# A change to a kernel

A Trainium2 kernel in raw Bass. Each change is traced through the code before it is run; then its result is given, and at the end why.

## The inputs

From the reference program:

~~~python
D_MODEL = 1024
BATCH = 1
SEQ = 512
DEPTH = 1
DEC_BATCH = 8
DEC_SEQ = 4
PAST_LEN = 4096
PAGE_SIZE = 128
N_META = 16
D_CONF = D_MODEL
CONF_K = 31
D_INNER = 2 * D_MODEL
SSM_HEAD_DIM = 64
SSM_HEADS = D_INNER // SSM_HEAD_DIM
SSM_GROUPS = 8
SSM_STATE = 128
SSM_K = 4
CONV_DIM = D_INNER + 2 * SSM_GROUPS * SSM_STATE
SSD_CHUNK = 128
SSM_NORM_GROUPS = SSM_GROUPS
N_GATES = 2
N_IN = 2 * D_CONF + D_INNER + CONV_DIM + SSM_HEADS + N_GATES * D_MODEL
N_EXPERT_GROUPS = 4
EXPERTS_PER_GROUP = 8
N_EXPERTS = N_EXPERT_GROUPS * EXPERTS_PER_GROUP
TOP_K_INNER = 2
D_EXPERT = D_MODEL // 4
EPS = 1e-6
kernel_name = "hybrid_conformer_ssd_hmoe_step"
~~~

The reference program's inputs, by name, type and shape:

~~~text
x_prompt: float32 [1, 512, 1024]
x_sample: float32 [8, 4, 1024]
state_conf_conv: float32 [1, 8, 30, 1024]
state_ssm_conv: float32 [1, 8, 3, 4096]
state_ssm: float32 [1, 8, 32, 64, 128]
meta_tokens: float32 [16, 1024]
norm_mix_w: float32 [1, 1024]
w_in: float32 [1, 1024, 10272]
conf_dw_w: float32 [1, 31, 1024]
conf_dw_b: float32 [1, 1024]
conf_ln_g: float32 [1, 1024]
conf_ln_b: float32 [1, 1024]
conf_out_w: float32 [1, 1024, 1024]
conf_out_b: float32 [1, 1024]
ssm_conv_w: float32 [1, 4, 4096]
ssm_conv_b: float32 [1, 4096]
dt_bias: float32 [1, 32]
a_log: float32 [1, 32]
d_skip: float32 [1, 32]
ssm_norm_w: float32 [1, 2048]
ssm_out_w: float32 [1, 2048, 1024]
gate_b: float32 [1, 2048]
w_o: float32 [1, 1024, 1024]
norm_ffn_w: float32 [1, 1024]
router_group_w: float32 [1, 1024, 4]
router_group_b: float32 [1, 4]
router_expert_w: float32 [1, 1024, 32]
router_expert_b: float32 [1, 32]
exp_w1: float32 [1, 32, 1024, 256]
exp_w3: float32 [1, 32, 1024, 256]
exp_w2: float32 [1, 32, 256, 1024]
norm_final_w: float32 [1024]
~~~

## The kernel

This version passes the check below. Parts that the changes do not touch are left out, as marked.

~~~python
from contextlib import ExitStack, contextmanager
import concourse.bass as bass
from concourse import mybir
F32 = mybir.dt.float32
F32R = mybir.dt.float32r
U32 = mybir.dt.uint32
ALU = mybir.AluOpType
ACT = mybir.ActivationFunctionType
AX_X = mybir.AxisListType.X
P = 128
D = 1024
KD = D // P
NSAMP, TSAMP = 8, 4
META, SEQ = 16, 512
SAMP = NSAMP * TSAMP
PROMPT = META + SEQ
T = SAMP + PROMPT
CK, SK = 31, 4
G = 8
HG = 4
NH = G * HG
HD = 64
# ... lines 23 to 27 left out
ORDER = [1, 2, 3, 4, 5, 0]
TILES = [(0, SAMP + META)] + CHUNKS[2:]
W_GV, W_GG, W_Z, W_X, W_B, W_C = 0, D, 2 * D, 4 * D, 6 * D, 7 * D
# ... lines 31 to 37 left out
UO = 208
USPLIT = 512 - UO
RING = 2
DVE_STEPS = 59
TRAIL = 14
# ... lines 43 to 49 left out
    def link(self, ins):
        ins.then_inc(self.sem, 1)
        self.n += 1
        self.eng.wait_ge(self.sem, self.base + self.n)
# ... lines 54 to 68 left out
def trunk(nc, A, O, keep):
# ... lines 70 to 72 left out
    with ExitStack() as ctx:
        def sb(name, shape, dt=F32):
            return ctx.enter_context(nc.sbuf_tensor(name, shape, dt))
        sem = ctx.enter_context(semaphores(nc))
        xh, xl = sb("xh", [P, KD, T], F32R), sb("xl", [P, KD, T], F32R)
        wh, wl = sb("wh", [P, RING, KD, P], F32R), sb("wl", [P, RING, KD, P], F32R)
# ... lines 79 to 85 left out
        h0 = scr[:, 0:2048].rearrange("p (i b n) -> p i b n", i=2, b=NSAMP)
        h0T = scr[:, 2048:4096].rearrange("p (i b m) -> p i b m", i=2, b=NSAMP)
        Bblk = scr[0:SAMP, 4096:5120].rearrange("p (b n) -> p b n", b=NSAMP)
# ... lines 89 to 115 left out
        cv = sb("cv", [P, 4, T])
# ... lines 117 to 120 left out
        ybuf = sb("ybuf", [P, 2, T])
        zc = sb("zc", [P, 2, T])
        Ed = sb("Ed", [P, 2, T])
        ds0 = sb("ds0", [1, NH])
        dsrow = cv[0:1, :, :].rearrange("p q t -> p (q t)")[:, 0:DI]
# ... lines 126 to 132 left out
        Tt = sb("Tt", [P, 2, 2, P])
# ... lines 134 to 136 left out
        xtl = sb("xtl", [P, 2, HG, HD])
# ... lines 138 to 147 left out
        pS, pT, pC, pY = (ctx.enter_context(nc.psum_tensor(n, [P, 512], F32)) for n in ("pS", "pT", "pC", "pY"))
        turn = (pT, pS)
        s_x, s_crow, s_conf, s_ssm, s_wdt, s_dtb = map(
            sem, ("s_x", "s_crow", "s_conf", "s_ssm", "s_wdt", "s_dtb"))
        s_w = [sem(f"s_w{i}") for i in range(RING)]
# ... lines 153 to 161 left out
        s_gc, s_u, s_ufree, s_raw, s_st, s_conv, s_thx, s_cv = map(
            sem, ("s_gc", "s_u", "s_ufree", "s_raw", "s_st", "s_conv", "s_thx", "s_cv"))
        s_cum, s_cumt, s_dect, s_decw, s_dec, s_gcb, s_R = map(
            sem, ("s_cum", "s_cumt", "s_dect", "s_decw", "s_dec", "s_gcb", "s_R"))
        s_pe1, s_L, s_T, s_W, s_xtl, s_hTd, s_pe2, s_y = map(
            sem, ("s_pe1", "s_L", "s_T", "s_W", "s_xtl", "s_hTd", "s_pe2", "s_y"))
        s_ga, s_cconv, s_z, s_yz, s_sq2, s_rec, s_yn = map(
            sem, ("s_ga", "s_cconv", "s_z", "s_yz", "s_sq2", "s_rec", "s_yn"))
        s_h0t, s_h0tev, s_Bblk, s_hs, s_hnew = map(sem, ("s_h0t", "s_h0tev", "s_Bblk", "s_hs", "s_hnew"))
# ... lines 171 to 175 left out
        c_dve, c_act, c_pool = map(sem, ("c_dve", "c_act", "c_pool"))
        block = ctx.enter_context(nc.Block())
        def settled(eng):
            eng.sem_inc(s_settled, 1)
        def low_done(eng, g, k):
            eng.wait_ge(s_wld, BLOCKS * g + k + 1)
        def split_next(g, k):
            return (g, k + RING) if k + RING < BLOCKS else (g + 1, k + RING - BLOCKS)
        def multiplied(eng, g, k):
            eng.wait_ge(s_u, U_TILES * g + U_OF[k] + 2)
        def low(eng, k):
            return eng.tensor_tensor(wl[:, k % RING], ring[:, k % RING], wh[:, k % RING].bitcast(F32), ALU.subtract)
        @block.sync
        def _(sp):
            sp.dma_start(crow[0:CK, :], A["conf_dw_w"][0]).then_inc(s_crow, 16)
# ... lines 191 to 195 left out
            for i in range(2):
                dst = crow[R_X + 5 * i:R_X + 5 * i + 5, :].rearrange("r (g c) -> r g c", g=G)
                src = cw[:, 0:DI].rearrange("k (g i c) -> i k g c", i=2, g=G)[i]
                sp.dma_start(dst[0:SK], src).then_inc(s_crow, 16)
                src = cb[:, 0:DI].rearrange("k (g i c) -> i k g c", i=2, g=G)[i]
# ... lines 201 to 204 left out
                dst = crow[R_NW + i:R_NW + i + 1, :].rearrange("r (g c) -> r g c", g=G)
                src = A["ssm_norm_w"].rearrange("k (g i c) -> i k g c", i=2, g=G)[i]
# ... lines 207 to 209 left out
            def w_block(g, k):
                first = [W_X + 2 * P * g, W_X + 2 * P * g + P, W_B + P * g, W_C + P * g, W_GV + P * g,
                         W_GG + P * g, W_Z + 2 * P * g, W_Z + 2 * P * g + P, W_GATE + P * g,
                         W_GATE + D + P * g][k]
                src = w_in.rearrange("(k p) n -> p k n", p=P)[:, :, bass.ds(first, P)]
                sp.dma_start(ring[:, k % RING], src).then_inc(s_w[k % RING], 16)
# ... lines 216 to 218 left out
            for k in range(RING):
# ... lines 220 to 224 left out
            sp.dma_start(O["new_conf_sample"][0][:, 0:CK - 1 - TSAMP, :],
                         A["state_conf_conv"][0][:, TSAMP:CK - 1, :]).then_inc(s_st_conf, 16)
            def states_in(g):
# ... lines 228 to 230 left out
                for i in range(2):
                    sp.dma_start(h0[:, i], src[g, i]).then_inc(s_h0, 16)
            def decays_in(g):
                if isinstance(g, int) and g == 0:
                    sp.wait_ge(s_decw, 16)
                else:
                    sp.wait_ge(s_hnew, 4 * g + 1)
# ... lines 238 to 240 left out
                rows = keep["decay"][0].rearrange("(g h) t -> g (h t)", g=G)[g]
                sp.dma_start(stage[:, 0:HG * T], rows.partition_broadcast(P)).then_inc(s_dec, 16)
                for h in range(2):
                    for i in range(2):
                        rows = keep["decay"][1].rearrange("(g i h) t -> g i h t", g=G, i=2)[g, i, h]
                        sp.dma_start(Ed[HD * h:HD * h + HD, i, :], rows.partition_broadcast(HD)).then_inc(s_dec, 16)
            def results_out(g):
                sp.wait_ge(s_hnew, 4 * g + 4 + 1)
                dst = O["new_ssm_sample"][0].rearrange("b (g i h) p n -> g i (h p) b n", i=2, h=2)
                for i in range(2):
                    sp.dma_start(dst[g, i], h0[:, i]).then_inc(s_st_h, 16)
# ... lines 252 to 260 left out
                sp.dma_start(O["new_conf_prompt"][0, 0][:, bass.ds(P * g, P)],
                             pa_rows[0:CK - 1, :]).then_inc(s_st_pa, 16)
                sp.dma_start(O["new_ssm_prompt"][0, 0].rearrange("(g i h) p n -> g (h p) i n", i=2, h=2)[g],
                             hout[:, :, :]).then_inc(s_st_hp, 16)
                for r in range(TSAMP):
                    sp.dma_start(O["new_conf_sample"][0][:, CK - 1 - TSAMP + r, bass.ds(P * g, P)],
                                 pa_rows[CK - 1 + NSAMP * r:CK - 1 + NSAMP * r + NSAMP, :]).then_inc(s_st_pa, 16)
                sp.wait_ge(s_yn, 2 * g + 2 + 1)
# ... lines 269 to 273 left out
            def blocks(g, ks):
                for k in ks:
                    low_done(sp, *((g, k - RING) if k >= RING else (g - 1, k - RING + BLOCKS)))
                    settled(sp)
                    w_block(g, k)
            def group(g, last=False):
                blocks(g, range(RING, 5))
# ... lines 281 to 289 left out
                if not last:
                    blocks(g + 1, range(RING))
            group(0)
            with sp.Fori(0, G - 2) as g1:
                group(g1 + 1)
            group(G - 1, last=True)
# ... lines 296 to 299 left out
            results_out(G - 1)
            conv_out(G - 1)
            sp.wait_ge(s_wraw, 32)
            sp.wait_ge(s_st_h, 32 * G + 1)
            sp.wait_ge(s_ast, 16 * G + 1)
            sp.wait_ge(s_yst, 16 * G + 1)
            sp.wait_ge(s_st_pk, 96 * G + 1)
            sp.wait_ge(s_st_pa, 80 * G + 1)
            sp.wait_ge(s_st_hp, 16 * G + 1)
            sp.wait_ge(s_st_conf, 16)
        @block.gpsimd
        def _(pool):
            for started in (s_st_h, s_pe1, s_pe2, s_yn, s_u, s_g, s_cconv, s_conv, s_y, s_hs, s_T,
                            s_out, s_hnew, s_ufree, s_pk, s_xtl, s_W, s_L,
# ... lines 314 to 327 left out
            Ub3 = Ub[:, :].rearrange("k (b r) -> k b r", b=NSAMP)
            mask(Ub3, ALU.is_ge, 0, [[TSAMP, NSAMP], [1, TSAMP]], -1)
            mask(Ub3, ALU.is_ge, 0, [[-TSAMP, NSAMP], [0, TSAMP]], 1)
            SLb3 = SLb[:, :].rearrange("k (b r) -> k b r", b=NSAMP)
            mask(SLb3, ALU.is_gt, 0, [[-TSAMP, NSAMP], [-1, TSAMP]], 1)
            mask(SLb3, ALU.is_ge, TSAMP - 1, [[TSAMP, NSAMP], [0, TSAMP]], -1)
            mask(Bm[:, :], ALU.is_ge, 0, [[-TSAMP, NSAMP]], 1)
            mask(Bm[:, :], ALU.is_ge, TSAMP - 1, [[TSAMP, NSAMP]], -1)
# ... lines 336 to 339 left out
            pool.memset(a_p[:, 0:CK - 1], 0.0).then_inc(s_const, 1)
            pool.wait_ge(s_pro, 1)
            pool.wait_ge(s_te, 4)
            with pool.Fori(0, G) as g:
                pool.wait_ge(s_y, 6 * g + 1)
# ... lines 345 to 353 left out
                for q, m in enumerate((2 * g, 2 * g + 1, G * 2 + g, G * 3 + g)):
                    pool.tensor_copy(raw_s[:, q, 0:SK - 1, :],
                                     stS[:, m, :].rearrange("p (b r) -> p r b", b=NSAMP)).then_inc(s_sts, 1)
                pool.wait_ge(s_cconv, g + 1)
                pool.wait_ge(s_yn, 2 * g + 1)
                settled(pool)
                pool.tensor_copy(gc[:, 0:R_X], cs[:, g, 0:R_X]).then_inc(s_gcb, 1)
                pool.tensor_copy(a_s[:, :, 0:CK - 1],
                                 stC[:, g, :].rearrange("p (b r) -> p b r", b=NSAMP)).then_inc(s_stc, 1)
                for j in range(6):
                    ci = ORDER[j]
                    S = CHUNKS[ci][1]
                    t4 = tail[0:S, ci, bass.ds(HG * g, HG)].unsqueeze(2).broadcast_to([S, HG, HD])
                    pool.wait_ge(s_T, 6 * g + j + 2)
                    settled(pool)
                    pool.tensor_tensor(xtl[0:S, j % 2, :, :], xdt[0:S, j % 2, :, :], t4,
                                       ALU.mult).then_inc(s_xtl, 1)
                    if 0 < j < 5:
                        d4 = Dl[:, ci, bass.ds(HG * g, HG)].unsqueeze(2).broadcast_to([P, HG, HD])
                        pool.wait_ge(s_y, 6 * g + j + 1)
                        settled(pool)
                        pool.tensor_tensor(hTd[:, :, :], hT[:, :, :], d4, ALU.mult).then_inc(s_hTd, 1)
                    if j == 5:
                        pool.wait_ge(s_hs, 4 * g + 1)
                        settled(pool)
                        pool.tensor_tensor(Bblk, Tt[0:SAMP, 1, 0, :].unsqueeze(1).broadcast_to([SAMP, NSAMP, N]),
                                           Bm[:, :].unsqueeze(2).broadcast_to([SAMP, NSAMP, N]),
                                           ALU.mult).then_inc(s_Bblk, 1)
                    if j == 0:
# ... lines 383 to 385 left out
                        for q in range(4):
                            pool.tensor_copy(pk[:, q, 3:27].rearrange("p (b r) -> p b r", b=NSAMP),
                                             raw_s[:, q, TSAMP:TSAMP + 3, :].rearrange("p r b -> p b r")).then_inc(s_pk, 1)
                        pool.wait_ge(s_ga, 2 * g + 2)
                        settled(pool)
                        pool.tensor_copy(pa[:, 0:CK - 1], a_p[:, PROMPT:PROMPT + CK - 1]).then_inc(s_pk, 1)
                        pool.tensor_copy(pa[:, CK - 1:62].rearrange("p (r b) -> p b r", b=NSAMP),
                                         a_s[:, :, CK - 1:CK - 1 + TSAMP]).then_inc(s_pk, 1)
        def u_cols(i, a, b):
            return pu[i % 2][:, UO + a:UO + b]
        @block.scalar
        def _(act):
# ... lines 398 to 403 left out
            for t, (c, S) in enumerate(TILES):
                k.link(act.activation(ybuf[0:S, :, :].rearrange("p a b -> p (a b)")[:, 0:D], xin[0:S, t, :],
# ... lines 406 to 409 left out
            def split(g, k):
                act.wait_ge(s_w[k % RING], BLOCKS // RING * 16 * g + 16 * (k // RING + 1))
                act.activation(wh[:, k % RING].rearrange("p k m -> p (k m)"),
                               ring[:, k % RING].rearrange("p k m -> p (k m)"), ACT.Copy).then_inc(s_wh, 1)
            for n in range(2 * len(TILES)):
                (c, S), h = TILES[n // 2], n % 2
                act.wait_ge(s_xt, n + 1)
                act.activation(xh[:, 4 * h:4 * h + 4, c:c + S], xt[n % 2][:, :, 0:S], ACT.Copy).then_inc(s_xh, 1)
# ... lines 418 to 430 left out
            for out, bank, f, s in ((cums, pC, ACT.Copy, s_cum), (tail, pY, ACT.Exp, s_te)):
                for ci, S in ((0, SAMP), (1, META)):
                    act.activation(out[0:S, ci, :], bank[0:S, NH * ci:NH * ci + NH], f).then_inc(s, 1)
                act.activation(out[:, 2:6, :].rearrange("p c h -> p (c h)"), bank[:, full], f).then_inc(s, 1)
            act.activation(Dl[:, 1:6, :], pY[:, 7 * NH:12 * NH].rearrange("p (c h) -> p c h", c=5),
                           ACT.Exp).then_inc(s_te, 1)
            act.wait_ge(s_cumt, 1)
            for n, f in enumerate((ACT.Copy, ACT.Exp)):
# ... lines 439 to 442 left out
            def closing(g):
# ... lines 444 to 447 left out
                act.activation(pk_rows[:, :, :].rearrange("r q c -> r (q c)"), pC[0:27, :], ACT.Copy).then_inc(s_outev, 1)
                act.wait_ge(s_out, 2 * g + 2 + 1)
                act.activation(hout[:, :, :].rearrange("p i n -> p (i n)"), pY[:, 0:2 * P], ACT.Copy).then_inc(s_outev, 1)
                act.activation(pa_rows[:, :], pY[0:62, 2 * P:3 * P], ACT.Copy).then_inc(s_outev, 1)
                for r in range(2):
                    act.wait_ge(s_sum, 2 * g + r + 1)
                    act.activation(zc[:, 0, 280 * r:280 * r + 280], turn[r][:, 0:280], ACT.Sqrt,
                                   scale=1.0 / (2 * P), bias=eps[:, :]).then_inc(s_root, 1)
            def group(g, is_first=False, is_last=False):
                U0 = U_TILES * g
                def split_behind(k):
                    if k + RING < BLOCKS or not is_last:
                        multiplied(act, g, k)
                        split(*split_next(g, k))
                def evac(r):
                    act.wait_ge(s_u, U0 + r + 2)
                def raw(q):
                    split_behind(q)
                    evac(q)
                    if q == 0:
                        act.wait_ge(s_conv, 4 * g + 1)
                        act.wait_ge(s_pk, 7 * g + 1)
                        act.wait_ge(s_y, 6 * g + 1)
                        act.wait_ge(s_pe2, 6 * g + 1)
                        act.wait_ge(s_gc, 3 * g + 3)
                    act.activation(raw_p[:, q, SK - 1:], u_cols(q, SAMP, T), ACT.Copy)
                    r = R_X + 5 * q
                    act.activation(cv[:, q, SAMP:T], u_cols(q, SAMP, T), ACT.Identity, scale=gc[:, r + SK - 1:r + SK],
                                   bias=gc[:, r + SK:r + SK + 1]).then_inc(s_raw, 1)
                    act.activation(raw_s[:, q, SK - 1:, :], u_cols(q, 0, SAMP).rearrange("p (b r) -> p r b", b=NSAMP),
                                   ACT.Copy).then_inc(s_ufree, 1)
                def silu(q):
                    act.wait_ge(s_conv, 4 * g + q + 2)
                    if q < 2:
                        if not is_first:
# ... lines 483 to 485 left out
                    act.activation(th[:, q % 2, SAMP:T], cv[:, q, SAMP:T], ACT.Tanh).then_inc(s_thx, 1)
                def silu_s():
                    act.wait_ge(s_cvs, g + 1)
                    act.activation(ths[:, :, :], cv[:, :, 0:SAMP], ACT.Tanh).then_inc(s_ths, 1)
                raw(0)
                if not is_first:
# ... lines 492 to 502 left out
                act.wait_ge(s_yn, 2 * g + 1)
                act.activation(zc[:, 0, :], u_cols(0, 0, T), ACT.Copy, scale=0.5).then_inc(s_ufree, 1)
                split_behind(5)
                evac(5)
                act.activation(zc[:, 1, :], u_cols(1, 0, T), ACT.Tanh, scale=0.5).then_inc(s_ufree, 1)
                def decay(j):
                    ci = ORDER[j]
                    c, S = CHUNKS[ci]
# ... lines 511 to 514 left out
                    act.wait_ge(s_pe2, 6 * g + max(j, 1))
                    for h in range(HG):
                        last = act.activation(L[0:S, h, 0:S], cumB[0:S, h, c:c + S], ACT.Relu,
                                              bias=gcum[0:S, ci, h:h + 1], scale=-1.0)
# ... lines 519 to 521 left out
                def rows(j):
                    ci = ORDER[j]
                    S = CHUNKS[ci][1]
                    src, dst = turn[j % 2], Tt[:, j % 2]
# ... lines 526 to 528 left out
                    act.wait_ge(s_pe2, 6 * g + max(j, 1))
                    if j < 2:
                        act.wait_ge(s_hs, 4 * g + 1)
                    for h in range(HG):
                        act.activation(xdt[0:S, j % 2, h, :], src[0:S, HD * h:HD * h + HD], ACT.Copy,
                                       scale=gdt[0:S, ci, h:h + 1])
# ... lines 535 to 539 left out
                def z(i):
# ... lines 541 to 544 left out
                    act.activation(th[:, i, :], u_cols(i, 0, T), ACT.Tanh, scale=0.5).then_inc(s_z, 1)
                    act.activation(zc[:, i, :], u_cols(i, 0, T), ACT.Copy).then_inc(s_ufree, 1)
                def gate(i):
# ... lines 548 to 551 left out
                    act.activation(gbuf[:, :], u_cols(i, 0, T), ACT.Tanh, bias=gc[:, R_GB + i:R_GB + i + 1],
# ... lines 553 to 556 left out
                def h0_copy(r):
                    act.wait_ge(s_h0t, 4 * g + r + 1)
                    act.wait_ge(s_pe2, 6 * g + 1)
                    act.activation(h0T[:, r // 2, 4 * (r % 2):4 * (r % 2) + 4, :].rearrange("p b m -> p (b m)"),
                                   turn[r % 2][:, :], ACT.Copy).then_inc(s_h0tev, 1)
# ... lines 562 to 578 left out
                act.activation(th[:, :, :], ybuf[:, :, :], ACT.Square).then_inc(s_sq2, 1)
                gate(1)
            group(0, is_first=True)
            with act.Fori(0, G - 2) as g1:
                group(g1 + 1)
            group(G - 1, is_last=True)
            closing(G - 1)
            act.wait_ge(s_gst, 32 * G + 1)
        @block.tensor
        def _(pe):
# ... lines 589 to 602 left out
            fill([(64 * j, crow[:, P * j:P * j + P]) for j in range(KD)]
                 + [(64 * g + R_DS + i, dsrow[:, P * (2 * g + i):P * (2 * g + i) + P])
                    for g in range(G) for i in range(2)])
            for t, (c, S) in enumerate(TILES):
# ... lines 607 to 618 left out
            for ci, (c, S) in enumerate(CHUNKS):
                for j in range(KD):
                    for n, (x, w) in enumerate(((xh, wdh), (xl, wdh), (xh, wdl))):
                        last = pe.matmul(pC[0:S, NH * ci:NH * ci + NH], x[:, j, c:c + S], w[:, j, :],
# ... lines 623 to 625 left out
            for ci, (c, S) in enumerate(CHUNKS):
                pe.matmul(pC[0:S, NH * ci:NH * ci + NH], (Ub if ci == 0 else U)[0:S, 0:S], aa[0:S, ci, :],
                          start=True, stop=True)
            for ci, (c, S) in enumerate(CHUNKS):
                pe.matmul(pY[0:S, NH * ci:NH * ci + NH], (SLb if ci == 0 else SL)[0:S, 0:S], aa[0:S, ci, :],
                          start=True, stop=True)
            for ci, (c, S) in enumerate(CHUNKS[1:], 1):
                last = pe.matmul(pY[:, NH * (6 + ci):NH * (7 + ci)], ones[0:S, :], aa[0:S, ci, :],
                                 start=True, stop=True)
            last.then_inc(s_tp, 1)
            pe.wait_ge(s_fillfree, 17)
            pe.wait_ge(s_cum, 3)
            for ci, (c, S) in enumerate(CHUNKS):
                out = pT[0:NH, c:c + S] if c + S <= T - CHUNK else pS[0:NH, 0:S]
                last = pe.transpose(out, cums[0:S, ci, :], ident[0:S, 0:S])
# ... lines 641 to 647 stand in the diff
                    last = pe.transpose(pC[0:27, P * q:P * q + P], pk[:, q, :], ident[:, :])
                last.then_inc(s_out, 1)
                for i in range(2):
                    pe.transpose(pY[:, P * i:P * i + P], hT[:, 2 * i:2 * i + 2, :].rearrange("n h p -> n (h p)"), ident[:, :])
                pe.transpose(pY[0:62, 2 * P:3 * P], pa[:, :], ident[:, :]).then_inc(s_out, 1)
                pe.wait_ge(s_sq2, g + 1)
                pe.wait_ge(s_hnew, 4 * g + 4 + 1)
                for r in range(2):
                    for i in range(2):
                        last = pe.matmul(turn[r][:, 0:280], ones[:, :], th[:, i, 280 * r:280 * r + 280],
                                         start=(i == 0), stop=(i == 1))
                    last.then_inc(s_sum, 1)
            def group(g, is_first=False):
# ... lines 661 to 679 stand in the diff
                    out = turn[j % 2]
                    if j == 0:
                        pe.wait_ge(s_cv, 5 * g + 5)
                    if j < 2:
                        pe.wait_ge(s_hnew, 4 * g + 1)
                        if not is_first:
                            pe.wait_ge(s_root, 2 * g)
                    else:
                        pe.wait_ge(s_T, 6 * g + j)
                    if S < P:
                        settled(pe)
                    for q in range(3):
                        pe.transpose(out[0:S, P * q:P * q + P], cv[:, q, c:c + S], ident[:, :])
                    pe.matmul(out[0:S, 3 * P:3 * P + S], cv[:, 2, c:c + S], cv[:, 3, c:c + S],
                              start=True, stop=True).then_inc(s_pe1, 1)
                def stage2(j):
                    ci = ORDER[j]
                    c, S = CHUNKS[ci]
                    pe.wait_ge(s_W, 6 * g + j + 2)
                    pe.wait_ge(s_xtl, 6 * g + j + 2)
                    pe.wait_ge(s_y, 6 * g + j + 1)
                    pe.wait_ge(s_outev, 3 * g + 1)
                    yv = pY[:, 0:2 * P].rearrange("p (i t) -> p i t", i=2)
                    for h in range(HG):
                        half = HD * (h % 2)
                        last = pe.matmul(yv[half:half + HD, h // 2, 0:S], xdt[0:S, j % 2, h, :], Lx[0:S, j % 2, h, 0:S],
                                         start=True, stop=True)
                    if ci >= 2:
# ... lines 708 to 723 stand in the diff
                    if r < 2:
                        pe.wait_ge(s_T, 6 * g + 6 + r)
                    else:
                        pe.wait_ge(s_h0tev, 4 * g + r - 1)
                    for b in range(4):
# ... lines 729 to 774 stand in the diff
            closing(G - 1)
        @block.vector
        def _(dve):
            k = Steps(dve, c_dve)
            def stt(out, in0, scalar, in1, op0=ALU.mult, op1=ALU.add):
                return dve.scalar_tensor_tensor(out=out, in0=in0, scalar=scalar, in1=in1, op0=op0, op1=op1)
            dve.memset(ss[:, :], 1.0).then_inc(s_ss, 1)
            k.link(dve.memset(eps[:, :], EPS))
            dve.wait_ge(s_ds0, 16)
            dve.tensor_copy(dsrow.rearrange("p (h c) -> p h c", h=NH),
                            ds0[:, :].unsqueeze(2).broadcast_to([1, NH, HD])).then_inc(s_dsr, 1)
            dve.wait_ge(s_fill, 1)
            k.link(dve.tensor_copy(cs[:, :, :], pS[:, :].rearrange("p (g r) -> p g r", g=G)[:, :, 0:NR]))
# ... lines 788 to 794 left out
            for t, (c, S) in enumerate(TILES):
                dve.tensor_scalar(xin[0:S, t, :], xin[0:S, t, :], ss[0:S, t:t + 1], None, ALU.mult).then_inc(s_xs, 1)
            n = 1
            def x_low(m):
                (c, S), h = TILES[m // 2], m % 2
                dve.wait_ge(s_xh, m + 1)
                dve.tensor_tensor(xl[:, 4 * h:4 * h + 4, c:c + S], xt[m % 2][:, :, 0:S],
                                  xh[:, 4 * h:4 * h + 4, c:c + S].bitcast(F32), ALU.subtract).then_inc(s_xl, 1)
            for t, (c, S) in enumerate(TILES):
# ... lines 804 to 835 left out
            for ci, (c, S) in enumerate(CHUNKS):
                last = dve.tensor_tensor(dtt[0:S, ci, :], pC[0:S, NH * ci:NH * ci + NH], dtb[0:S, :], ALU.add)
            k.link(last)
            k.link(dve.tensor_scalar(tmp1[:, :, :], dtt[:, :, :], 0.0, None, ALU.max))
            stt(tmp2[:, :, :], tmp1[:, :, :], -2.0, dtt[:, :, :]).then_inc(s_dte, 1)
# ... lines 841 to 843 left out
            stt(aa[:, :, :], dtt[:, :, :], -1.0, expA[:, :].unsqueeze(1).broadcast_to([P, 6, NH]),
# ... lines 845 to 851 left out
            def conf_taps(g, js):
                for j in js:
                    wj = gc[:, R_CW + j:R_CW + j + 1]
                    outs = (aout if j == CK - 1 else cacc)
                    o_p = outs[:, SAMP:T]
                    i_p = a_p[:, j:j + PROMPT]
                    if j == CK - 1:
                        dve.wait_ge(s_ast, 16 * g + 1)
                    if j == 0:
                        bias = gc[:, R_CB:R_CB + 1]
                        k.link(dve.tensor_scalar(o_p, i_p, wj, bias, ALU.mult, ALU.add))
                    else:
                        if j == CK - 1:
                            dve.tensor_scalar(aout[:, 0:SAMP], csum[:, :], gc[:, R_CB:R_CB + 1], None, ALU.add)
                        ins = stt(o_p, i_p, wj, cacc[:, SAMP:T])
                        if j == CK - 1:
# ... lines 868 to 879 stand in the diff
            def scaled(g):
                for r in range(2):
                    dve.wait_ge(s_root, 2 * g + r + 1)
                dve.reciprocal(zc[:, 1, :], zc[:, 0, :]).then_inc(s_rec, 1)
                dve.wait_ge(s_rec, g + 1)
                dve.wait_ge(s_yst, 16 * g + 1)
                for i in range(2):
                    stt(yout[:, i, :], ybuf[:, i, :], gc[:, R_NW + i:R_NW + i + 1], zc[:, 1, :],
                        ALU.mult, ALU.mult).then_inc(s_yn, 1)
            def group(g, is_first=False, is_last=False):
                def ssm_samples():
                    src = raw_s[:, :, :, :]
                    seen = bass.AP(src.tensor, src.offset,
                                   [src.ap[0], [(SK - 1 + TSAMP) * NSAMP, 4], [1, SAMP], [NSAMP, SK]])
                    taps = gc[:, R_X:R_X + 20].rearrange("p (q r) -> p q r", q=4)
                    prod = ybuf[:, :, :].rearrange("p i t -> p (i t)")[:, 0:4 * SAMP * SK]
                    prod = prod.rearrange("p (q s j) -> p q s j", q=4, j=SK)
                    k.link(dve.tensor_tensor(prod, seen,
                                             taps[:, :, 0:SK].unsqueeze(2).broadcast_to([P, 4, SAMP, SK]), ALU.mult))
                    k.link(dve.tensor_reduce(win[:, :, :], prod, AX_X, ALU.add))
                    bias = taps[:, :, SK].unsqueeze(2).unsqueeze(3).broadcast_to([P, 4, TSAMP, NSAMP])
                    dve.tensor_tensor(cv[:, :, 0:SAMP].rearrange("p q (b r) -> p q r b", b=NSAMP),
                                      win[:, :, :].rearrange("p q (r b) -> p q r b", b=NSAMP), bias,
                                      ALU.add).then_inc(s_cvs, 1)
                def silu_s():
                    dve.wait_ge(s_ths, g + 1)
                    stt(cv[:, :, 0:SAMP], ths[:, :, :], 1.0, cv[:, :, 0:SAMP], ALU.add, ALU.mult).then_inc(s_cv, 1)
                def ssm_conv(q):
# ... lines 908 to 911 left out
                    o_p = cv[:, q, SAMP:T]
                    for j in range(SK - 1):
                        wj = gc[:, r + j:r + j + 1]
                        ins = stt(o_p, raw_p[:, q, j:j + PROMPT], wj, o_p)
# ... lines 916 to 919 left out
                def silu(q):
                    dve.wait_ge(s_thx, 4 * g + q + 1)
                    stt(cv[:, q, SAMP:T], th[:, q % 2, SAMP:T], 1.0, cv[:, q, SAMP:T], ALU.add, ALU.mult).then_inc(s_cv, 1)
                def stage1(j):
                    ci = ORDER[j]
                    S = CHUNKS[ci][1]
                    um = (Ub if ci == 0 else U)[0:S, 0:S]
                    rows, L = Tt[:, j % 2], Lx[:, j % 2]
# ... lines 928 to 930 left out
                                      cbm[0:S, j % 2, 0:S].unsqueeze(1).broadcast_to([S, HG, S]),
                                      ALU.mult).then_inc(s_W, 1)
                def stage2(j):
                    ci = ORDER[j]
                    c, S = CHUNKS[ci]
                    dve.wait_ge(s_pe2, 6 * g + j + 2)
                    yv = pY[:, 0:2 * P].rearrange("p (i t) -> p i t", i=2)[:, :, 0:S]
                    if ci == 1:
                        for i in range(2):
                            stt(ybuf[:, i, c:c + S], cv[:, i, c:c + S], gc[:, R_DS + i:R_DS + i + 1], yv[:, i, :])
                    else:
                        v = yi[:, :, 0:S]
                        k.link(dve.tensor_tensor(v, pC[:, 0:2 * P].rearrange("p (i t) -> p i t", i=2)[:, :, 0:S],
                                                 Ed[:, :, c:c + S], ALU.mult))
                        k.link(dve.tensor_tensor(v, v, yv, ALU.add))
                        for i in range(2):
                            last = stt(ybuf[:, i, c:c + S], cv[:, i, c:c + S], gc[:, R_DS + i:R_DS + i + 1],
                                       yi[:, i, 0:S])
                    st = pC[:, 2 * P:4 * P].rearrange("p (h q) -> p h q", h=HG)
                    if ci == 1:
                        last = dve.tensor_copy(hT[:, :, :], st)
                    elif ci > 1:
                        dve.wait_ge(s_hTd, 4 * g + j)
                        last = dve.tensor_tensor(hT[:, :, :], hTd[:, :, :], st, ALU.add)
                    last.then_inc(s_y, 1)
                def trail(n):
                    if not is_first:
                        conf_taps(g - 1, [next(behind) for _ in range(n)])
                def taps(n):
                    conf_taps(g, [next(ahead) for _ in range(n)])
# ... lines 961 to 966 stand in the diff
                trail(2)
                if not is_first:
                    scaled(g - 1)
                silu(0)
                split(g, 3)
                ssm_conv(1)
                if not is_first:
                    conf_samples(g - 1)
                trail(2)
# ... lines 976 to 984 left out
                assert is_first or next(behind, None) is None
# ... lines 986 to 993 left out
                stt(a_s[:, :, CK - 1:], zc[:, 1, 0:SAMP].rearrange("p (b r) -> p b r", b=NSAMP), 1.0,
                    zc[:, 0, 0:SAMP].rearrange("p (b r) -> p b r", b=NSAMP), ALU.add, ALU.mult).then_inc(s_ga, 1)
                stt(a_p[:, CK - 1:], zc[:, 1, SAMP:T], 1.0, zc[:, 0, SAMP:T], ALU.add, ALU.mult).then_inc(s_ga, 1)
# ... lines 997 to 1006 left out
                        stage1(j + 2)
                    if j in (0, 2):
                        split(g, 8 + j // 2)
                dve.wait_ge(s_z, 2 * g + 2)
                dve.wait_ge(s_ufree, U_TILES * g + 8 + 1)
                k.link(stt(zc[:, :, :], th[:, :, :], 1.0, zc[:, :, :], ALU.add, ALU.mult))
                taps(4)
                if not is_last:
                    split(g + 1, 0)
# ... lines 1016 to 1030 stand in the diff
            group(0, is_first=True)
            with dve.Fori(0, G - 2) as g1:
                k.enter(g1, DVE_STEPS)
# ... lines 1034 to 1042 stand in the diff
NE, NGR, EPG, DE = 32, 4, 8, 256
SLOT = 128
PAIRS = 2 * (SAMP + SEQ)
OVER = (PAIRS - NE) // SLOT
NTILE = NE + OVER
NSORT = -(-PAIRS // P)
MAXT = -(-(SAMP + SEQ) // SLOT)
BIG = 3.0e38
def mixer(nc, A, O, keep):
    cs, x1, ones = keep["cs"], keep["x1"], keep["ones"]
    with ExitStack() as ctx:
        def sb(name, shape, dt=F32):
            return ctx.enter_context(nc.sbuf_tensor(name, shape, dt))
# ... lines 1056 to 1067 left out
        rs = sb("rs", [P, T])
# ... lines 1069 to 1084 left out
        c_dve = sem("m_dve")
        block = ctx.enter_context(nc.Block())
# ... lines 1087 to 1102 left out
        @block.sync
# ... lines 1104 to 1128 left out
        @block.gpsimd
# ... lines 1130 to 1134 left out
        @block.tensor
        def _(pe):
            def sum_block(ps, j, rhs):
                for a, b in ((0, USPLIT), (USPLIT, T)):
                    last = pe.matmul(cols(ps, a, b), ones[:, :], rhs[:, a:b], start=(j == 0), stop=(j == KD - 1))
                return last
            def product(r, m, w_cols, hi, lo, K, split_sem, per):
# ... lines 1142 to 1146 left out
                for j in range(K):
                    if r in (0, KD):
                        pe.wait_ge(split_sem, j // per + 1)
                    for n, (w, x) in enumerate(((vh, hi), (vh, lo), (vl, hi))):
                        for a, b in ((0, USPLIT), (USPLIT, T)):
# ... lines 1152 to 1168 left out
            for m in range(SSM + CONF, SSM + CONF + WO):
# ... lines 1170 to 1172 left out
                for t, (c, S) in enumerate(OT):
# ... lines 1174 to 1177 left out
                    for k in range(4):
                        for n, (x, w) in enumerate(((mh, vh), (ml, vh), (mh, vl))):
# ... lines 1180 to 1186 left out
        @block.scalar
        def _(act):
# ... lines 1189 to 1209 left out
            act.activation(rs[:, :], rr[:, :], ACT.Sqrt).then_inc(s_root, 1)
# ... lines 1211 to 1239 left out
            for t, (c, S) in enumerate(OT):
# ... lines 1241 to 1246 left out
        @block.vector
        def _(dve):
            k = Steps(dve, c_dve)
            def stt(out, in0, scalar, in1, op0=ALU.mult, op1=ALU.add):
                return dve.scalar_tensor_tensor(out=out, in0=in0, scalar=scalar, in1=in1, op0=op0, op1=op1)
# ... lines 1252 to 1256 left out
            def ssm_block(n):
                dve.wait_ge(s_p, n + 1)
                dve.wait_ge(s_g[n % 4], 16 * (n // 4 + 1))
                stt(mg[:, n, :], gt[:, n % 4, :], 1.0, cols(pm[n % 2], 0, T), ALU.add, ALU.mult).then_inc(s_gfree, 1)
# ... lines 1261 to 1275 left out
            k.link(dve.tensor_scalar(rs[:, :], cols(po, 0, T), 1.0 / D, EPS, ALU.mult, ALU.add))
            dve.reciprocal(rr[:, :], rs[:, :]).then_inc(s_inv, 1)
            dve.wait_ge(s_root, 1)
            for j in range(KD):
                k.link(stt(aconv[:, j, :], aconv[:, j, :], cs[:, j, R_LG:R_LG + 1], rs[:, :], ALU.mult, ALU.mult))
                dve.tensor_scalar(aconv[:, j, :], aconv[:, j, :], cs[:, j, R_LB:R_LB + 1], None,
                                  ALU.add).then_inc(s_lin, 1)
                if j:
                    dve.wait_ge(s_tan, j)
                    stt(aconv[:, j - 1, :], sq[:, (j - 1) % 2, :], 1.0, aconv[:, j - 1, :],
# ... lines 1286 to 1290 left out
            stt(aconv[:, KD - 1, :], sq[:, (KD - 1) % 2, :], 1.0, aconv[:, KD - 1, :],
# ... lines 1292 to 1300 left out
            for n in range(KD):
# ... lines 1302 to 1304 left out
                k.link(stt(ya[:, n % 2, :], gt[:, m % 4, :], 1.0, ya[:, n % 2, :], ALU.add, ALU.mult))
# ... lines 1306 to 1314 left out
            for h in range(2):
                low(14 + h)
                for t, (c, S) in enumerate(OT):
                    dve.wait_ge(s_o, NT * h + t + 1)
                    v = x1[0:S, t, 512 * h:512 * h + 512]
                    stt(v, bank(h, t)[0:S, :], 0.5, v).then_inc(s_x1, 1)
# ... lines 1321 to 1324 left out
def route(nc, A, O, keep):
    x1, ident, ones, place, wgt = (keep[n] for n in ("x1", "ident", "ones", "pos", "wgt"))
    with ExitStack() as ctx:
        def sb(name, shape, dt=F32):
            return ctx.enter_context(nc.sbuf_tensor(name, shape, dt))
# ... lines 1330 to 1382 left out
        c_dve, c_pool = sem("r_dve"), sem("r_pool")
        block = ctx.enter_context(nc.Block())
        @block.sync
        def _(sp):
# ... lines 1387 to 1391 left out
            for t, (c, S) in enumerate(OT):
# ... lines 1393 to 1399 left out
        @block.gpsimd
        def _(pool):
# ... lines 1402 to 1421 left out
            for q in range(2):
                for t, (c, S) in enumerate(OT):
# ... lines 1424 to 1428 left out
        @block.tensor
        def _(pe):
            def turn(t):
# ... lines 1432 to 1441 left out
            turn(0)
            for t, (c, S) in enumerate(OT):
                if t + 1 < NT:
                    turn(t + 1)
# ... lines 1446 to 1458 left out
        @block.scalar
# ... lines 1460 to 1463 left out
        @block.vector
        def _(dve):
# ... lines 1466 to 1468 left out
            def stt(out, in0, scalar, in1, op0=ALU.mult, op1=ALU.add):
                k.link(dve.scalar_tensor_tensor(out=out, in0=in0, scalar=scalar, in1=in1, op0=op0, op1=op1))
# ... lines 1471 to 1481 left out
            for t, (c, S) in enumerate(OT):
# ... lines 1483 to 1494 left out
            for t, (c, S) in enumerate(OT):
# ... lines 1496 to 1518 left out
            stt(ei[:, :, :], ok[:, 0], -BIG, ei[:, :, :])
# ... lines 1520 to 1530 left out
            stt(gm[:, :], gp[:, :], 1.0, gm[:, :], ALU.add, ALU.mult)
# ... lines 1532 to 1549 left out
            for n in range(2, MAXT):
                stt(ntl[:, :], cnt, float(SLOT * n), ntl[:, :], ALU.is_gt, ALU.add)
# ... lines 1552 to 1555 left out
            for n, edge in enumerate((tend, base)):
# ... lines 1557 to 1560 left out
            stt(base[:, :], base[:, :], -float(SLOT), start[:, :])
# ... lines 1562 to 1569 left out
            k.link(dve.tensor_copy(keep["first"][:, :], fst[0:1, :]))
# ... lines 1571 to 1578 left out
def experts(nc, A, O, keep):
    ident = keep["ident"]
    with ExitStack() as ctx:
        def sb(name, shape, dt=F32):
            return ctx.enter_context(nc.sbuf_tensor(name, shape, dt))
# ... lines 1584 to 1589 left out
        xh, xl = sb("xch", [P, 2, KD, P], F32R), sb("xcl", [P, 2, KD, P], F32R)
# ... lines 1591 to 1596 left out
        py = ctx.enter_context(nc.psum_tensor("ey", [P, 1024], F32))
# ... lines 1598 to 1602 left out
        s_zero, s_xh, s_xl, s_h, s_th, s_s, s_act, s_at, s_ah, s_al, s_y, s_yev = map(sem, (
# ... lines 1604 to 1606 left out
        block = ctx.enter_context(nc.Block())
# ... lines 1608 to 1639 left out
        def is_last(i):
            return isinstance(i, int) and i == NTILE - 1
        def is_first(i):
# ... lines 1643 to 1690 left out
        def _(pe):
# ... lines 1692 to 1717 left out
            def down(i, b):
# ... lines 1719 to 1727 left out
                last.then_inc(s_y, 1)
# ... lines 1729 to 1738 left out
        def _(act):
# ... lines 1740 to 1745 left out
            def split_down(i, b):
                act.wait_ge(s_w2[b], loads(i, b))
                act.wait_ge(s_y, finished(i - 2))
# ... lines 1749 to 1752 left out
            def rows(i, b, c):
                act.wait_ge(s_h, finished(i - 2))
                act.activation(xh[:, b], xc[:, :, bass.ds(c, P)], ACT.Copy).then_inc(s_xh, 1)
            def store(i, b):
                act.wait_ge(s_y, finished(i))
# ... lines 1758 to 1760 left out
            def step(i, b):
# ... lines 1762 to 1773 left out
                act.wait_ge(s_y, finished(i - 2))
# ... lines 1775 to 1785 left out
        def _(dve):
# ... lines 1787 to 1794 left out
            def split_down(i, b):
                dve.wait_ge(s_y, finished(i - 1))
# ... lines 1797 to 1801 left out
            def rows(i, b, c):
                dve.wait_ge(s_xh, finished(i))
                dve.wait_ge(s_h, finished(i - 2))
                low(xl[:, b], xc[:, :, bass.ds(c, P)], xh[:, b]).then_inc(s_xl, 1)
            def step(i, b):
# ... lines 1807 to 1819 left out
                dve.wait_ge(s_y, finished(i - 2))
# ... lines 1821 to 1829 left out
def finish(nc, A, O, keep):
    pos, wgt = keep["pos"], keep["wgt"]
    with ExitStack() as ctx:
        def sb(name, shape, dt=F32):
            return ctx.enter_context(nc.sbuf_tensor(name, shape, dt))
# ... lines 1835 to 1843 left out
        s_x1, c_dve = [sem(f"f_x1{n}") for n in range(2)], sem("f_dve")
        block = ctx.enter_context(nc.Block())
# ... lines 1846 to 1913 left out
def program(nc, A, O):
    with ExitStack() as ctx:
        def sb(name, shape, dt=F32):
            return ctx.enter_context(nc.sbuf_tensor(name, shape, dt))
# ... lines 1918 to 1955 left out
~~~

## The check

Each version is built for the chip and then run in the instruction-level simulator with its race detector on. The run must end, and the outputs must be finite and agree with the reference within bounds. A version can fail by a data race, a semaphore race, a deadlock, NaN or inf, wrong values, a read of memory that it has not written, or a refusal by the build. The simulator fills memory that was never written with NaN and refuses most reads of bytes that still belong to an earlier tile.

## Change 1, to the kernel above

~~~diff
--- before.py
+++ after.py
@@ -641,7 +641,18 @@
             last.then_inc(s_cumt, 1)
             pe.wait_ge(s_te, 4)
             pe.wait_ge(s_dect, 4)
+            def states_added(g, r):
+                pe.wait_ge(s_Bblk, g + 1)
+                if r < 2:
+                    pe.wait_ge(s_h0tev, 4 * g + r + 3)
+                else:
+                    pe.wait_ge(s_hnew, 4 * g + r)
+                i, q = r // 2, r % 2
+                pe.matmul(turn[r % 2][:, :], xtl[0:SAMP, 1, 2 * i:2 * i + 2, :],
+                          Bblk[:, 4 * q:4 * q + 4, :], start=True, stop=True).then_inc(s_hs, 1)
             def closing(g):
+                for r in (2, 3):
+                    states_added(g, r)
                 pe.wait_ge(s_y, 6 * g + 6 + 1)
                 pe.wait_ge(s_pk, 7 * g + 7 + 1)
                 for q in range(4):
@@ -661,19 +672,18 @@
                 U0 = U_TILES * g
                 def free(r):
                     pe.wait_ge(s_ufree, U0 + max(r, 1))
-                def block(k, halves=(0, 1)):
+                def block(k, first=0, end=KD):
                     r = U_OF[k]
-                    for h in halves:
-                        if h == 0:
-                            free(r)
-                            low_done(pe, g, k)
-                        for j in range(4 * h, 4 * h + 4):
-                            for n, (w, x) in enumerate(((wh, xh), (wh, xl), (wl, xh))):
-                                for a, b in ((0, USPLIT), (USPLIT, T)):
-                                    last = pe.matmul(u_cols(r, a, b), w[:, k % RING, j, :], x[:, j, a:b],
-                                                     start=(j == 0 and n == 0), stop=(j == KD - 1 and n == 2))
-                        if h == 1:
-                            last.then_inc(s_u, 1)
+                    if first == 0:
+                        free(r)
+                        low_done(pe, g, k)
+                    for j in range(first, end):
+                        for n, (w, x) in enumerate(((wh, xh), (wh, xl), (wl, xh))):
+                            for a, b in ((0, USPLIT), (USPLIT, T)):
+                                last = pe.matmul(u_cols(r, a, b), w[:, k % RING, j, :], x[:, j, a:b],
+                                                 start=(j == 0 and n == 0), stop=(j == KD - 1 and n == 2))
+                    if end == KD:
+                        last.then_inc(s_u, 1)
                 def stage1(j):
                     ci = ORDER[j]
                     c, S = CHUNKS[ci]
@@ -708,16 +718,20 @@
                         for i in range(2):
                             pe.matmul(pC[:, P * i:P * i + S], hT[:, 2 * i:2 * i + 2, :], cv[:, 3, c:c + S],
                                       start=True, stop=True)
-                    if ci == 0:
-                        pe.wait_ge(s_h0tev, 4 * g + 4)
-                        for i in range(2):
-                            for b in range(NSAMP):
-                                last = pe.matmul(pC[:, P * i + TSAMP * b:P * i + TSAMP * b + TSAMP],
-                                                 h0T[:, i, b, :], cv[:, 3, TSAMP * b:TSAMP * b + TSAMP],
-                                                 start=True, stop=True)
-                    else:
-                        last = pe.matmul(pC[:, 2 * P:4 * P], Tt[0:S, j % 2, 0, :], xtl[0:S, j % 2, :, :], start=True, stop=True)
-                    last.then_inc(s_pe2, 1)
+                    if ci:
+                        pe.matmul(pC[:, 2 * P:4 * P], Tt[0:S, j % 2, 0, :], xtl[0:S, j % 2, :, :], start=True,
+                                  stop=True).then_inc(s_pe2, 1)
+                def samples(r):
+                    i, q = r // 2, r % 2
+                    pe.wait_ge(s_h0tev, 4 * g + r + 1)
+                    if r == 0:
+                        pe.wait_ge(s_y, 6 * g + 6)
+                    for b in range(4 * q, 4 * q + 4):
+                        c = P * i + TSAMP * b
+                        last = pe.matmul(pC[:, c:c + TSAMP], h0T[:, i, b, :], cv[:, 3, TSAMP * b:TSAMP * b + TSAMP],
+                                         start=True, stop=True)
+                    if r == 3:
+                        last.then_inc(s_pe2, 1)
                 def states_turned(r):
                     if r == 0:
                         pe.wait_ge(s_h0, 32 * g + 32)
@@ -729,46 +743,45 @@
                         last = pe.transpose(turn[r % 2][:, P * b:P * b + P], h0[:, r // 2, 4 * (r % 2) + b, :],
                                             ident[:, :])
                     last.then_inc(s_h0t, 1)
-                def states_added(r):
-                    pe.wait_ge(s_Bblk, g + 1)
-                    if r < 2:
-                        pe.wait_ge(s_h0tev, 4 * g + r + 3)
-                    else:
-                        pe.wait_ge(s_hnew, 4 * g + r)
-                    i, q = r // 2, r % 2
-                    pe.matmul(turn[r % 2][:, :], xtl[0:SAMP, 1, 2 * i:2 * i + 2, :],
-                              Bblk[:, 4 * q:4 * q + 4, :], start=True, stop=True).then_inc(s_hs, 1)
                 block(0)
                 if not is_first:
                     closing(g - 1)
                 for k in range(1, 6):
                     block(k)
-                block(6, (0,))
+                block(6, 0, 4)
                 stage1(0)
                 stage1(1)
-                block(6, (1,))
+                block(6, 4)
                 stage2(0)
                 stage1(2)
-                block(7, (0,))
+                block(7, 0, 4)
                 stage2(1)
                 stage1(3)
-                block(7, (1,))
+                block(7, 4)
                 stage2(2)
                 stage1(4)
-                block(8, (0,))
+                block(8, 0, 4)
                 stage2(3)
                 stage1(5)
                 states_turned(0)
-                block(8, (1,))
+                block(8, 4)
                 stage2(4)
                 states_turned(1)
-                block(9, (0,))
+                block(9, 0, 2)
                 states_turned(2)
+                block(9, 2, 4)
                 states_turned(3)
+                samples(0)
+                block(9, 4, 5)
+                samples(1)
+                block(9, 5, 6)
                 stage2(5)
-                block(9, (1,))
-                for r in range(4):
-                    states_added(r)
+                samples(2)
+                block(9, 6, 7)
+                samples(3)
+                block(9, 7)
+                for r in (0, 1):
+                    states_added(g, r)
             group(0, is_first=True)
             with pe.Fori(0, G - 1) as g1:
                 group(g1 + 1)
@@ -868,12 +881,24 @@
                             ins.then_inc(s_cconv, 1)
                         else:
                             k.link(ins)
-            def conf_samples(g):
-                    dve.wait_ge(s_yn, 2 * g + 2 + 1)
+            def states_new(g, rs):
+                for r in rs:
+                    dve.wait_ge(s_hs, 4 * g + r + 2)
+                    dve.wait_ge(s_h0t, 4 * g + 4)
+                    for b in range(4):
+                        bb, i = 4 * (r % 2) + b, r // 2
+                        last = stt(h0[:, i, bb, :], h0[:, i, bb, :],
+                                   Ed[:, i, TSAMP * bb + TSAMP - 1:TSAMP * bb + TSAMP],
+                                   turn[r % 2][:, P * b:P * b + P])
+                    last.then_inc(s_hnew, 1)
+            def conf_samples(g, room=None):
+                    if room is None:
+                        dve.wait_ge(s_yn, 2 * g + 2 + 1)
+                        room = ybuf[:, :, :].rearrange("p i t -> p (i t)")
                     n = CK - 1 + TSAMP
                     src = a_s[:, :, :]
                     seen = bass.AP(src.tensor, src.offset, [src.ap[0], [n, NSAMP], [1, TSAMP], [1, CK]])
-                    prod = ybuf[:, :, :].rearrange("p i t -> p (i t)")[:, 0:SAMP * CK]
+                    prod = room[:, 0:SAMP * CK]
                     w = gc[:, R_CW:R_CW + CK].unsqueeze(1).unsqueeze(1).broadcast_to([P, NSAMP, TSAMP, CK])
                     k.link(dve.tensor_tensor(prod.rearrange("p (b t j) -> p b t j", b=NSAMP, t=TSAMP), seen, w, ALU.mult))
                     k.link(dve.tensor_reduce(csum[:, :], prod.rearrange("p (s j) -> p s j", j=CK), AX_X, ALU.add))
@@ -961,6 +986,8 @@
                 behind, ahead = iter(range(CK - TRAIL, CK)), iter(range(CK - TRAIL))
                 trail(4)
                 split(g, 2)
+                if not is_first:
+                    states_new(g - 1, (2, 3))
                 dve.wait_ge(s_gc, 3 * g + 3)
                 dve.wait_ge(s_y, 6 * g + 1)
                 ssm_conv(0)
@@ -1016,15 +1043,10 @@
                 stage2(5)
                 dve.wait_ge(s_y, 6 * g + 6 + 1)
                 stt(ybuf[:, :, :], ybuf[:, :, :], 0.5, zc[:, :, :], ALU.mult, ALU.mult).then_inc(s_yz, 1)
-                for r in range(4):
-                    dve.wait_ge(s_hs, 4 * g + r + 2)
-                    dve.wait_ge(s_h0t, 4 * g + 4)
-                    for b in range(4):
-                        bb, i = 4 * (r % 2) + b, r // 2
-                        last = stt(h0[:, i, bb, :], h0[:, i, bb, :],
-                                   Ed[:, i, TSAMP * bb + TSAMP - 1:TSAMP * bb + TSAMP],
-                                   turn[r % 2][:, P * b:P * b + P])
-                    last.then_inc(s_hnew, 1)
+                if is_last:
+                    conf_samples(g, cv[:, :, :].rearrange("p q t -> p (q t)"))
+                    conf_taps(g, range(CK - TRAIL, CK - TRAIL + 2))
+                states_new(g, (0, 1))
                 if not is_last:
                     split(g + 1, 1)
                 assert next(ahead, None) is None
@@ -1034,9 +1056,10 @@
                 group(g1 + 1)
                 k.leave(G - 2)
             group(G - 1, is_last=True)
+            states_new(G - 1, (2, 3))
+            conf_taps(G - 1, range(CK - TRAIL + 2, CK - TRAIL + 7))
             scaled(G - 1)
-            conf_samples(G - 1)
-            conf_taps(G - 1, range(CK - TRAIL, CK))
+            conf_taps(G - 1, range(CK - TRAIL + 7, CK))
 OT = [(0, SAMP)] + CHUNKS[2:]
 NT = len(OT)
 ROW = [0] + [SAMP + P * t for t in range(NT - 1)]
~~~

### Trace

1. The diff, in order.
 - PE, before `closing`: `states_added` becomes a function of `(g, r)`. `closing(g)` first runs r = 2, 3. Touches `xtl` slot 1, `Bblk`, `turn` (pT, pS), `s_Bblk`, `s_h0tev`, `s_hnew`, `s_hs`.
 - PE `block`: halves become a range `first..end` over j. Touches the `pu` banks, `s_u`, `free`, `low_done`.
 - PE `stage2`: the ci == 0 products leave for `samples(r)`. Touches `pC`, `h0T`, `cv[:,3]`, `s_pe2`, `s_y`.
 - PE schedule: block 9 is cut at 2, 4, 5, 6, 7. Only states 0 and 1 stay at the end of the group.
 - DVE: new `states_new(g, rs)`. `conf_samples` takes an optional `room`.
 - DVE group start: `states_new(g - 1, (2, 3))` after `split(g, 2)`.
 - DVE group end: in the last group, `conf_samples` into `cv` and taps 17, 18; then states 0, 1.
 - DVE after the loop: states 2, 3, taps 19 to 23, `scaled`, taps 24 to 30.

2. Does `block` still open and close each accumulation once? For k = 9 the ranges are 0-2, 2-4, 4-5, 5-6, 6-7, 7-8. `start` holds only at j = 0, n = 0; `stop` only at j = 7, n = 2. `free` and `low_done` run at first = 0, and `s_u` rises only at end = 8. Blocks 6, 7, 8 use 0-4 and 4-8, and `block(0)` to `block(5)` use the defaults. What runs between the pieces goes to pT, pS, pC and pY. The Trainium skill's PSUM page says a start clears bits only in its own bank, so the open `pu` sums survive. Closed.

3. Is the `s_pe2` count kept? j = 0..4 have ci = 1..5 and each increments. j = 5 has ci = 0 and does not; `samples(3)` does. That is six per group. DVE `stage2(5)` waits `s_pe2 >= 6g + 7`, which with the starting 1 is the sixth. The pY products of `stage2(5)` are issued before `samples(3)`, and the TensorE page says matmuls complete in program order, so the count also covers pY.

4. May `samples(0)` write pC before `stage2(5)` has made its waits? The old holder of pC is chunk j = 4, read by DVE `stage2(4)`. `samples(0)` waits `s_y >= 6g + 6`: 1 + 5 increments, so j = 0..4 are done. The Activation read of pC is for `pk_rows` in closing, and `stage2(0)` already waits `s_outev >= 3g + 1`. The columns are 0-15, 16-31, 128-143, 144-159, the same set as before. Each product is start and stop, so clearing the bits harms no finished data.

5. Are the h0T blocks present? `h0_copy(r)` writes `h0T[:, r//2, 4*(r%2)...]` and raises `s_h0tev`; `samples(r)` reads i = r//2, b from 4(r%2), after `4g + r + 1`. It matches for r = 0..3. The next overwrite waits `s_pe2 >= 6(g+1) + 1`, past `samples(3)`.

6. Can the new order on PE block? Formerly `states_turned(2)` and `(3)` came before the end of block 9 too, waiting `s_h0tev` 4g+1 and 4g+2. Before j = 4 the old code waited `s_W`, `s_xtl` and `s_y` of `stage2(5)` and `s_h0tev >= 4g + 4`. The new code asks `s_y >= 6g + 6` there and only 4g + 2 copies, and asks the rest later. No activity that needed block 9 finished can have fed the old waits. The new ones are no stronger at any point of block 9.

7. Trace states r = 0..3, g = 0. PE group end: r = 0 waits `s_h0tev >= 3` (copy 2 has left pT), r = 1 waits 4 (copy 3 has left pS); `s_hs` goes 1 to 3. DVE waits 2 and 3, reads pT then pS, and `s_hnew` goes 1 to 3. In group 1, after `block(0)`, PE r = 2 waits `s_hnew >= 2`, so pT is read; r = 3 waits 3, so pS is read; `s_hs` goes to 5. DVE waits 4 and 5 and raises `s_hnew` to 5. A middle group g = 3: waits 14, 15 on `s_hnew`, then 16, 17 on `s_hs`. Last, g = 7: `closing(G - 1)` waits 30, 31, met by `states_new(g, (0, 1))` of the last group, and DVE waits 32, 33 in the trailing `states_new(G - 1, (2, 3))`, met by PE r = 2, 3 in `closing(G - 1)`.

8. Is there a cycle in group g? PE `closing(g-1)` later waits `s_hnew >= 4(g-1) + 5`. DVE reaches its increment after `trail(4)` and `split(g, 2)`. That split needs the Activation's high part of block 2. `raw(0)` opens with `split_behind(0)`, whose `multiplied` needs only block 0, and PE issues block 0 before closing. The load of block 2 waits `low_done(g, 0)`, done by DVE at the end of the previous group. `trail(4)` takes taps 17-20, not tap 30 with its `s_ast` wait. No cycle there.

9. Could the SP queue hold back blocks while `results_out(g-1)` or `decays_in(g)` waits for the later `s_hnew`? Their calls are in lines left out (281-289). `results_out(G - 1)` and `conv_out(G - 1)` run after the last group, so the loop's form handles g - 1 in group g. `decays_in` tests g == 0 on its own argument. `blocks(g, range(RING, 5))` is printed ahead of that stretch; its waits are for lows 0, 1, 2, and DVE finishes `split(g, 2)` before `states_new`. With that placement nothing is starved; the exact lines are not seen.

10. Are delayed operands overwritten? `xtl` slot 1 is next written by Pool at j = 1 after `s_T >= 6(g+1) + 3`. Activation `rows` for j < 2 waits `s_hs >= 4(g+1) + 1`, which covers the PE reads. `Bblk` is rewritten only after Pool's own wait on the same value. `Ed` and the next decays wait `s_hnew >= 4(g+1) + 1`. The store of `h0` waits the same value. The pT and pS sums wait `4g + 5`, and `stage1(0)` and `stage1(1)` wait `s_hnew` too. No two engines meet in a bank.

11. Is `cv` free as scratch in the last group? It takes 32 × 31 = 992 of 2240 columns: q = 0 whole and 432 columns of q = 1. `s_pe2 >= 6g + 7` closes all PE reads, and `samples` reads only from column 1680. DVE's own reads in `stage2(5)` are closed by `dve.wait_ge(s_y, 6 * g + 6 + 1)`. The Activation tanh reads were waited through `s_thx` and `s_ths`. No later group uses `cv`.

12. Are `a_s` and `csum` ready that early? The DVE write of `a_s` precedes several linked steps and the `s_y` wait on the FIFO engine. Pool's history copy precedes its `hTd` products, waited as `s_hTd >= 4g + j` for ci > 1. The multiply and reduce are linked, so the same-engine read warned of on the VectorE page is fenced. `csum` of group g - 1 was used at tap 30 in the trail, earlier on this queue, and the linked multiply's wait closes that read before the reduce overwrites it.

13. Step counts and taps: `states_new` has no link, and the looped groups keep theirs, so `DVE_STEPS` = 59 holds. Extra links occur only after `k.leave`. The taps 17-18, 19-23, 24-30 make 14 = `TRAIL`, in order. `scaled` in between uses `zc`, `ybuf` and `yout`, not `cacc`. Its wait on `s_root` needs PE closing, whose `s_hnew >= 33` comes from the call before it.

14. No fault was found. The riskiest access is the postponed pair of state products into pT and pS across the group boundary; `pe.wait_ge(s_hnew, 4 * g + r)` closes it before, and the wait on `4 * g + 4 + 1` after. The remaining doubt is the unseen SP order of step 9. The forecast is a pass.

Verdict before the run: it passes the check (chance of passing: 85 in 100).

### Result

The version passed the check. It also gave the right result on a Trainium2 chip.

## Why change 1 passed

A near version failed with a data race:

~~~text
PsumBankConflict: PSUM bank conflict (core 0): DVE READ(pY) and the earlier PE WRITE(pY) both use PSUM bank 7, partitions 0-31, and nothing orders them: the earlier instruction is PE instruction #795 and engine DVE is only synchronized with PE instructions through #772.
Prior Instruction I-2445 :  PE Matmult out=[dt.float32@pY_set+264:[[512, 128], [1, 4]]] in=[dt.float32@cv_set+1688:[[2240, 128], [1, 4]], dt.float32@x1_set+2304:[[5120, 128], [1, 128]]] start_tensor_calc=True stop_tensor_calc=True tile_size=(128, 128) tile_position=(0, 0) 
[cut]
~~~

From that version to this one:

~~~diff
--- before.py
+++ after.py
@@ -725,7 +725,9 @@
                     i, q = r // 2, r % 2
                     pe.wait_ge(s_h0tev, 4 * g + r + 1)
+                    if r == 0:
+                        pe.wait_ge(s_y, 6 * g + 6)
                     for b in range(4 * q, 4 * q + 4):
-                        c = 2 * P + SAMP * i + TSAMP * b
-                        last = pe.matmul(pY[:, c:c + TSAMP], h0T[:, i, b, :], cv[:, 3, TSAMP * b:TSAMP * b + TSAMP],
+                        c = P * i + TSAMP * b
+                        last = pe.matmul(pC[:, c:c + TSAMP], h0T[:, i, b, :], cv[:, 3, TSAMP * b:TSAMP * b + TSAMP],
                                          start=True, stop=True)
                     if r == 3:
@@ -768,11 +770,11 @@
                 block(9, 0, 2)
                 states_turned(2)
-                samples(0)
                 block(9, 2, 4)
                 states_turned(3)
+                samples(0)
+                block(9, 4, 5)
                 samples(1)
-                block(9, 4, 5)
+                block(9, 5, 6)
                 stage2(5)
-                block(9, 5, 6)
                 samples(2)
                 block(9, 6, 7)
@@ -964,7 +966,6 @@
                     else:
                         v = yi[:, :, 0:S]
-                        states = (pC[:, 0:2 * P].rearrange("p (i t) -> p i t", i=2)[:, :, 0:S] if ci
-                                  else pY[:, 2 * P:2 * P + 2 * SAMP].rearrange("p (i t) -> p i t", i=2))
-                        k.link(dve.tensor_tensor(v, states, Ed[:, :, c:c + S], ALU.mult))
+                        k.link(dve.tensor_tensor(v, pC[:, 0:2 * P].rearrange("p (i t) -> p i t", i=2)[:, :, 0:S],
+                                                 Ed[:, :, c:c + S], ALU.mult))
                         k.link(dve.tensor_tensor(v, v, yv, ALU.add))
                         for i in range(2):
~~~

The easiest break is `samples(0)`. It now issues before `stage2(5)` and so ahead of that function's `pe.wait_ge(s_y, 6 * g + j + 1)`. At that point DVE may still be in `stage2(4)`, reading pC and pY.

The near version shows the fault. Its `samples` had no `s_y` wait and wrote pY from column 2 * P. The message's write at pY+264 with cv+1688 is i = 0, b = 2, so it belongs to `samples(0)`. The DVE read is likely the `yv` read of `stage2(4)`, columns 0 to 255; the message does not name that instruction. Disjoint columns did not help, because both accesses use bank 7, partitions 0-31. The rule is in the message and in the Trainium skill's PSUM page: order engines by bank and quadrant, not by address.

Here `if r == 0: pe.wait_ge(s_y, 6 * g + 6)` orders it. `s_y` starts at 1 and five chunks bring it to 6g + 6. Each increment sits on the chunk's last DVE instruction, after the reads of pC and pY. The samples go back to pC, and DVE reads them only after `s_pe2 >= 6g + 7`, raised by `samples(3)`. Moving to pC without the wait would likely race with the pC reads of `stage2(4)`; not run.

The trace in hindsight. The forecast was right. Step 4 decided it: it asked who still holds pC, named `stage2(4)`, and closed the access with `s_y >= 6g + 6`, counted as 1 + 5. Step 3 supplied the other side, six `s_pe2` increments per group with the last from `samples(3)`. Step 14 ranked the postponed state products as riskier; their counts in step 7 recompute correctly (2 and 3 for group 0, 30 to 33 for group 7). One sentence is false: step 6 ends by saying that the new waits are no stronger at any point of block 9. `states_turned(2)` with its wait on `s_h0tev` now comes before j = 2, where the old code had it only after j = 3. The step's conclusion stands, because the old code already made that wait before block 9 was finished. Step 9 rested on left-out SP lines, so its order of `results_out` and `decays_in` was a guess. The clean run settles that no deadlock comes from it in this version.

To carry over. When matmuls are moved ahead of the function whose waits covered them, check that they carry their own wait for the last reader of the whole PSUM bank. Unused columns of a bank that another engine is reading are not free.
